# A change to a kernel

A Trainium2 kernel in Tile. Each change is traced through the code before it is run; then its result is given, and at the end why.

## The inputs

From the reference program:

~~~python
D_MODEL = 1024
BATCH = 1
SEQ = 512
DEPTH = 1
DEC_BATCH = 1
DEC_SEQ = 64
PAST_LEN = 256
CHUNK = 64
ML_HEADS = 4
ML_DHEAD = D_MODEL // ML_HEADS
ML_WIDTH = ML_HEADS * ML_DHEAD
CONV_W = 4
ATT_HEADS = 16
ATT_DHEAD = D_MODEL // ATT_HEADS
ATT_WIDTH = ATT_HEADS * ATT_DHEAD
BAND_CHUNKS = 8
MAX_REL = 128
D_FF = ((8 * D_MODEL) // 3 + 127) // 128 * 128
ALPHA = (2.0 * DEPTH) ** 0.25
BETA = (8.0 * DEPTH) ** -0.25
LN_EPS = 1e-5
NEG_INF = -1e30
SEG_SIZES = (ML_WIDTH,) * 4 + (ML_HEADS,) * 2 + (ATT_WIDTH,) * 3 + (D_MODEL,) * 2
SPLIT_IDX = [int(s) for s in np.cumsum(SEG_SIZES)[:-1]]
IN_WIDTH = int(sum(SEG_SIZES))
kernel_name = 'hybrid_streaming_mlstm_bandattn_step'
~~~

The reference program's inputs, by name, type and shape:

~~~text
x_prompt: float32 [1, 512, 1024]
x_sample: float32 [1, 64, 1024]
state_ml_conv: float32 [1, 1, 3, 2048]
state_ml_C: float32 [1, 1, 4, 256, 256]
state_ml_n: float32 [1, 1, 4, 256]
state_ml_m: float32 [1, 1, 4]
cache_att_k: float32 [1, 1, 256, 16, 64]
cache_att_v: float32 [1, 1, 256, 16, 64]
w_in: float32 [1, 1024, 9224]
b_ml_i: float32 [1, 4]
b_ml_f: float32 [1, 4]
ml_conv_w: float32 [1, 4, 2048]
ml_conv_b: float32 [1, 2048]
ml_norm_g: float32 [1, 1024]
att_rel_bias: float32 [1, 16, 257]
w_ml_proj: float32 [1, 1024, 1024]
w_att_proj: float32 [1, 1024, 1024]
w_out: float32 [1, 1024, 1024]
ffn1_w_gu: float32 [1, 1024, 5632]
ffn1_w_down: float32 [1, 2816, 1024]
ffn2_w_gu: float32 [1, 1024, 5632]
ffn2_w_down: float32 [1, 2816, 1024]
ln1_g: float32 [1, 1024]
ln1_b: float32 [1, 1024]
ln2_g: float32 [1, 1024]
ln2_b: float32 [1, 1024]
ln3_g: float32 [1, 1024]
ln3_b: float32 [1, 1024]
~~~

## The kernel

This version passes the check below. Parts that the changes do not touch are left out, as marked.

~~~python
import heapq
from collections import deque
from contextlib import ExitStack, nullcontext
import concourse.bass as bass
import concourse.tile as tile
from concourse import mybir
from concourse.masks import make_identity
from concourse._compat import with_exitstack
F32 = mybir.dt.float32
F32R = mybir.dt.float32r
I32 = mybir.dt.int32
AF = mybir.ActivationFunctionType
ALU = mybir.AluOpType
PSUM = bass.MemoryType.PSUM
P = 128
NP_ = 512
NS = 64
T = NP_ + NS
D = 1024
KT = D // P
FF = 2816
FT = FF // P
# ... lines 23 to 26 left out
ALPHA = 2.0 ** 0.25
EPS = 1e-5
# ... lines 29 to 35 left out
class Order:
# ... lines 37 to 46 left out
    def pop(self):
        t, _, fn = heapq.heappop(self.heap)
        self.now = max(self.now, t)
        fn()
    def tick(self):
        while self.heap and self.heap[0][0] <= self.now and self.ready <= self.now:
            t = self.now
            self.pop()
# ... lines 55 to 60 left out
    def force(self, cond):
        while not cond():
            if self.heap:
                self.pop()
            elif next(self.bg[0][1], self) is self:
                self.bg.popleft()
    def drain(self):
        while self.heap:
            self.pop()
@with_exitstack
def tile_layer(ctx: ExitStack, tc: tile.TileContext, ins, outs):
    nc = tc.nc
    PE, ACT, DVE, POOL, SP = nc.tensor, nc.scalar, nc.vector, nc.gpsimd, nc.sync
# ... lines 74 to 78 left out
    wpool = ctx.enter_context(tc.tile_pool(name="wpool", bufs=2))
    slots = ctx.enter_context(tc.tile_pool(name="slots", bufs=24))
# ... lines 81 to 90 left out
    def nm(s):
        uid[0] += 1
        return f"{s}_{uid[0]}"
    def slot(dt, pool=None, tag="s", **kw):
        return (pool or slots).tile([P, T], dt, tag=tag, name=nm(tag), **kw)
# ... lines 96 to 110 left out
        mm(ps, wh, xl, False, False)
        mm(ps, wl, xh, False, stop)
    def transpose(out, in_, idn):
        PE.transpose(out, in_, idn)
        od.now += 110
    def act(out, in_, func=AF.Copy, **kw):
        return ACT.activation(out, in_, func, **kw)
    def tt(out, a, b, op, eng=None):
        return (eng or DVE).tensor_tensor(out, a, b, op=op)
    def stt(out, a, s, b, op0, op1):
        return DVE.scalar_tensor_tensor(out=out, in0=a, scalar=s, in1=b, op0=op0, op1=op1)
    def ts(out, a, s1, s2, op0, op1=None, eng=None):
        kw = {} if op1 is None else {"op1": op1}
        return (eng or DVE).tensor_scalar(out=out, in0=a, scalar1=s1, scalar2=s2, op0=op0, **kw)
    def pround(out, in_):
        return ts(out, in_, 1.0, 0.0, ALU.mult, ALU.add, eng=POOL)
    def blank(out, like, behind=None):
        with tc.issue_after(behind.ins) if behind is not None else nullcontext():
            ts(out, like, 0.0, 0.0, ALU.mult, ALU.add, eng=POOL)
    NWB = 4
    HOT = 300
    WARM = 8
    LAST = {1: 5, 2: 5}
# ... lines 134 to 140 stand in the diff
        | {("ap", j) for j in range(KT)} | {("gu2", 1, 1)}
    FILL = ((), (), (), (60, 61, 62))
    EARLY = [("gu2", 0, 0), ("gu2", 0, 1), ("gu2", 1, 0)]
    EARLY1 = []
    GR = 2150
    L_MEAN, L_STATS, L_SUMS, L_SPREAD = 300, 1440, 1300, 2300
    L_JOINT = 3200
    plan = []
    wst = {"dma": 0, "conv": 0, "taken": 0, "used": 0, "stop": 0}
    raws, parts = {}, {}
    k0a, added = [], {}
    class Stays:
        def __init__(self, tiles):
            self.tiles = tiles
        def __getitem__(self, key):
            a = key[1].start
            return self.tiles[a // 512][:, a % 512:a % 512 + P]
    class Pieces(Stays):
        def __getitem__(self, key):
            a, b = key[1].start, key[1].stop
            return self.tiles[a // 512][:, a % 512:a % 512 + b - a]
    def stay(c, raw):
        n = plan[c][1].shape[1]
        pieces = []
        for a in range(0, n, 512):
            m = min(512, n - a)
            hi, lo = stay_room.pop(0)()
            act(hi[:, :m], raw[:, a:a + m])
            tt(lo[:, :m], raw[:, a:a + m], f(hi[:, :m]), ALU.subtract)
            pieces.append((hi, lo))
        parts[c] = kept[plan[c][0]] = tuple(Stays(t) for t in zip(*pieces))
    stay_room = []
    def add_lo(lo, hi, src):
        act(lo, f(hi), scale=-1.0)
        return POOL.dma_start(lo, src, accum_op=ALU.add)
    def early(pool, key, group):
        c = [k for k, _ in plan].index(key)
        raw = wpool.tile([P, 1024], F32, tag="wr", name=nm("wr"), bufs=2)
        SP.dma_start(raw, plan[c][1])
        hi, lo = parts[c] = tuple(pool.tile([P, 1024], F32R, tag=t, name=nm(t), bufs=len(group)) for t in ("eh", "el"))
        act(hi, raw)
        add_lo(lo, hi, plan[c][1])
    ds = {}
    def split_ds(c):
        name, j, what = plan[c][0]
        hi = wpool.tile([P, 1024], F32R, tag="wh", name=nm("wh"), bufs=NWB)
        lo = wpool.tile([P, 1024], F32R, tag="wl", name=nm("wl"), bufs=NWB)
        if c in raws:
            ds["a" if what == "a" else "u"] = raws.pop(c)
        r1, r2 = ds.get("a"), ds.get("u")
        def put(a, t, behind=None):
            n = t.shape[1]
            ds["hi"] = act(hi[:, a:a + n], t)
# ... lines 194 to 200 stand in the diff
                q = ds["q"] = [room() for _ in range(2)]
                ds["r"] = [room() for _ in range(2)] if j else [q[1]] * 2
                for i in range(2):
                    tt(q[i], (r1[:, 512:], r2[:, :512])[i], r2[:, 512:], ALU.add)
                for i in range(2):
                    put(512 * i, q[i])
            elif what == "t":
                q = ds.pop("q")[1]
                for i, r in enumerate(ds.pop("r")):
                    tt(r, q, r1[:, 512 * (1 - i):512 * (2 - i)], ALU.add)
                    q = r
                    put(512 * i, r)
                del ds["a"]
            else:
                put(0, ds.pop("u")[:, :512])
        elif what == "t":
            q = ds["q"] = ds["room"]()
            tt(q, r2[:, :512], r2[:, 512:], ALU.add)
            tt(r2[:, 512:], r1[:, 512:], r2[:, 512:], ALU.add)
            for i in range(2):
                r = r1[:, 512 * (1 - i):512 * (2 - i)]
                tt(r, q, r, ALU.add)
                q = r
                put(512 * i, r)
            ds["t", j] = ds["hi"]
        elif what == "u":
            put(0, r2[:, 512:])
# ... lines 228 to 234 stand in the diff
    def pump(limit=2):
        while True:
            c = wst["conv"]
            if wst["dma"] < len(plan) and plan[wst["dma"]][0] in EARLY + EARLY1:
                wst["dma"] += 1
                continue
            if c < len(plan) and plan[c][0] in EARLY + EARLY1:
                if c not in parts:
                    return
                wst["conv"] += 1
                continue
            if wst["dma"] < min(len(plan), c + 2):
                i = wst["dma"]
                if plan[i][0][0][:2] == "ds" and plan[i][0][2] in ("tb" if plan[i][0][0] == "dsap" else "ub"):
# ... lines 249 to 258 stand in the diff
                wst["dma"] += 1
                continue
            if c < wst["stop"] and plan[c][0][0][:2] == "ds" and plan[c][0][2] == "b" and plan[c][0][0] != "dsap" and not ds.get("go"):
                return
            if c < wst["stop"] and plan[c][0][0][:2] == "ds" and c < wst["taken"] + 4 and wst["used"] < NWB:
                split_ds(c)
                wst["used"] += 1
                wst["conv"] += 1
                continue
            if c < wst["stop"] and plan[c][0][0][:2] != "ds" and c < wst["taken"] + limit and wst["used"] < NWB:
                raw = raws.pop(c)
                n = plan[c][1].shape[1]
                if plan[c][0] in STAY:
                    stay(c, raw)
                    wst["conv"] += 1
                    continue
                hi = wpool.tile([P, 1024], F32R, tag="wh", name=nm("wh"), bufs=NWB)
                if plan[c][0] == "if":
                    r3 = raw[:, :n].rearrange("p (k c) -> p k c", c=64)
                    h3 = hi.rearrange("p (k c) -> p k c", c=P)
                    act(h3[:, :, 0:64], r3)
                    tt(h3[:, :, 64:128], r3, f(h3[:, :, 0:64]), ALU.subtract)
                    parts[c] = (hi, None)
                else:
                    lo = wpool.tile([P, 1024], F32R, tag="wl", name=nm("wl"), bufs=NWB)
                    step = n if plan[c][0] not in PIECES else 512
                    for a in range(0, n, step):
                        step = min(step, n - a)
                        front = k0a[0] if plan[c][0] == ("in", 42) else wst["sq"] if plan[c][0] == ("in", 48) else None
                        with tc.issue_after(front.ins) if front is not None else nullcontext():
                            act(hi[:, a:a + step], raw[:, a:a + step])
                        if plan[c][0] in ADDED:
                            added[plan[c][0]] = add_lo(lo[:, :n], hi[:, :n], plan[c][1])
                            continue
                        before = wst.pop("behind", None)
                        with tc.issue_after(before.ins) if before is not None else nullcontext():
                            wst["lo"] = tt(lo[:, a:a + step], raw[:, a:a + step], f(hi[:, a:a + step]), ALU.subtract)
                    parts[c] = (hi, lo)
                wst["used"] += 1
                wst["conv"] += 1
                continue
            return
    def take(key):
        c = wst["taken"]
        assert plan[c][0] == key, (plan[c][0], key)
        wst["taken"] += 1
        if wst["conv"] <= c:
# ... lines 306 to 309 left out
    def done(c):
        del parts[c]
        wst["used"] -= plan[c][0] not in EARLY + EARLY1 and plan[c][0] not in STAY
# ... lines 313 to 327 left out
    def gemm(tiles, xs, cbs, passes=NORMAL, tags=None):
        ids = {}
        pss = {}
        last = {}
        for p, (tl, _) in enumerate(passes):
            for t in tl:
                last[t] = p
        for p, (tl, hl) in enumerate(passes):
            nch = len(tiles[tl[0]])
            for c in range(nch):
# ... lines 338 to 359 left out
                for t in tl:
                    if last[t] == p and not isinstance(ids[t, c], tuple):
# ... lines 362 to 365 left out
    def joined(keys, xs, cbs):
        pss = {(t, hf): bank("mm" if t == 0 else "aux")[:, :HALVES[hf][1]] for t in range(2) for hf in range(2)}
        last = len(DC) - 1
        for c, ts_ in [(c, (0, 1)) for c in range(last)] + [(last, (0,)), (last, (1,))]:
            ids = {t: take(keys[t][c]) for t in ts_}
            k0, nk = DC[c]
            for i in range(nk):
                ww = slice(i * P, (i + 1) * P)
                st, sp = k0 + i == 0, c == last and i == nk - 1
                for t in ts_:
                    wh, wl = parts[ids[t]]
                    for hf in range(2):
                        xh, xl = xs.get(k0 + i, hf)
                        mm(pss[t, hf], wh[:, ww], hs(xh, hf), st, False)
                        mm(pss[t, hf], wh[:, ww], hs(xl, hf), False, False)
                        mm(pss[t, hf], wl[:, ww], hs(xh, hf), False, sp)
                        od.tick()
            for t in ts_:
                done(ids[t])
                if c == last:
                    for hf in range(2):
                        cbs[t](hf, pss[t, hf])
    def one(key):
        return [[(key, (0, KT))]]
    w_in = ins["w_in"]
    DC = ((0, 8), (8, 8), (16, 6))
    DS = (2, 4, 6)
    DL = 6
    CF = {5: (2,), 6: (0, 2), 7: (0, 2)}
    stops = []
    def plan_ffn(n):
        for j in range(CL[n]):
            for e in range(2):
# ... lines 399 to 405 stand in the diff
        for j, c, *again in order:
            if str(c)[0] in "atub":
                g = 1 - len(c) // 2
                k = f"ds{n}" if g else f"dsf{n}"
                plan.append(((k, j, c[0]), ins[f"w_dn{n}"][j + (c[0] == "t")][:, g * KT * P:(g + 1) * KT * P] if c[0] in "at" else None))
                continue
            k0, nk = DC[c]
            plan.append(((f"dn{n}", j, c, *again), ins[f"w_dn{n}"][j][:, k0 * P:(k0 + nk) * P]))
        stops.append(len(plan))
    def plan_in(cols_):
        for c in cols_:
            plan.append((("in", c), w_in[c]))
    plan_ffn(1)
    plan_in((48, 40, 32))
    plan.append(("if", ins["w_if"]))
    plan_in((59,))
    stops.append(len(plan))
    for j in range(1, KT):
        plan_in((*((49,) if j == 1 else ()), 40 + j, 32 + j))
    plan_in((*range(64, 70), 58))
    for j in range(0, KT, 2):
        a, b = ins["w_ap"][j], ins["w_ap"][j + 1]
        plan += [(("dsap", j, x), w) for x, w in (("a", a), ("u", b), ("b", b[:, :512]), ("t", None))]
# ... lines 429 to 431 left out
    plan += [(("mp", j), ins["w_mp"][j]) for j in range(KT)]
    plan += [(("o", j), ins["w_o"][j]) for j in range(KT)]
    plan_ffn(2)
    stops.append(len(plan))
    wst["stop"] = stops[0]
    X = Act([(slot(F32R), slot(F32R)) for _ in range(KT)])
# ... lines 438 to 440 left out
    xr = [slot(F32) for _ in range(KT)]
    for c in range(3):
        parts[c] = tuple(wpool.tile([P, 1024], F32R, tag=t, name=nm(t), bufs=NWB) for t in ("wh", "wl"))
    wst["dma"] = wst["conv"] = wst["used"] = 3
# ... lines 445 to 448 left out
    for k0 in range(0, KT, 2):
# ... lines 450 to 455 left out
        SP.dma_start(w0[:, 1, ww], ins["w_gu1"][FT, :, ww])
# ... lines 457 to 463 left out
    POOL.memset(one_, 1.0)
# ... lines 465 to 468 left out
    POOL.memset(mhalf, -0.5)
    ones_d = const.tile([P, P], F32, name="ones_d")
    POOL.memset(ones_d, 1.0 / D)
    onec = const.tile([P, 1], F32, name="onec")
    POOL.memset(onec, 1.0 / D)
# ... lines 474 to 476 left out
    for _ in range(WARM):
        PE.matmul(idle[:, 0:P], one_, one_, start=True, stop=True)
    def split_x(hf, k):
        hi, lo = X.p[k]
        a = ACT.activation(hs(hi, hf), hs(xr[k], hf), AF.Copy)
        wst["behind"] = tt(hs(lo, hf), hs(xr[k], hf), hs(f(hi), hf), ALU.subtract)
        return a
    prev = None
    for k0 in range(0, KT, 2):
        ww = slice(k0 * P, (k0 + 2) * P)
        for c in (0, 1, 2):
            hi, lo = parts[c]
            with tc.issue_after(prev.ins) if prev is not None else nullcontext():
                prev = ACT.activation(hi[:, ww], w0[:, c, ww], AF.Copy)
            tt(lo[:, ww], w0[:, c, ww], f(hi)[:, ww], ALU.subtract)
            if c < 2:
                with tc.issue_after(prev.ins):
                    prev = split_x(0, k0 + c)
    for k in range(KT):
        split_x(1, k)
    with tc.issue_after(prev.ins):
        act(ones_r, one_, scale=1.0 / P)
    first.close()
    def rsqrt_cols(pool, v, n, tag):
        y = pool.tile([P, n], F32, tag=tag, name=nm(tag))
        return y, POOL.tensor_tensor(y, v, mhalf[:, :n], op=ALU.pow)
    class Norm:
        def __init__(self, xs, scale, eps, gi, final=None, keep=False, away=None):
# ... lines 505 to 507 left out
            lp = self.lp = self.stack.enter_context(tc.tile_pool(name=nm("ln"), bufs=1, reuse_waits="tile"))
# ... lines 509 to 536 left out
        def collect(self, j, hf, ps):
# ... lines 538 to 547 left out
            else:
# ... lines 549 to 554 left out
                if j < KT - 1 and (self.away is None or j + 1 not in DS):
# ... lines 556 to 561 left out
        def take(self, j, cc, ps, op, last=False):
            d = self.d[j][:, cc]
            self.taken = tt(d, d, ps, op)
            if last:
# ... lines 566 to 571 left out
        def shift(self, hf, dh):
# ... lines 573 to 584 left out
            if self.away is not None and hf == 1:
                for j in range(2, DL):
                    later(600 if j < 4 else 12000, lambda j=j: self.whole(j))
        def moments(self, j, hf, dh):
# ... lines 589 to 595 left out
            last = tt(s2, s2, sq, ALU.add)
            if j == KT - 1 and self.away is not None:
                wst["behind"] = last
# ... lines 599 to 605 left out
        def stats(self, hf):
# ... lines 607 to 611 left out
            with tc.high_priority(offset=HOT):
# ... lines 613 to 615 left out
                if not hf and self.gi != 1:
                    wst["sq"] = square
                    stops.pop(0)
                    wst["stop"] = stops[0]
# ... lines 620 to 642 left out
        def rows(self):
            self.gb = [slot(F32)[:, :512] for _ in range(4)]
            for i, t in enumerate(self.gb):
                with tc.issue_after(wst["load"].ins):
                    SP.dma_start(t, ins["ln3"][:, i * 512:(i + 1) * 512])
        def turned(self, hf, dh, sq):
# ... lines 649 to 662 left out
            with tc.high_priority(offset=HOT):
                m = self.lp.tile([P, 3], F32, tag="m2", name=nm("m"), bufs=2)
                act(m[:, :nb], st[:, 0:nb])
                rs, _ = self.rsqrt(hf, st)
            z = {}
            for q in range(2):
                for b in range(nb):
                    z[b, q] = slot(F32)[:, :512]
                    last = stt(z[b, q], pts[b, q], m[:, b:b + 1], self.gb[q], ALU.subtract, ALU.mult)
            with tc.issue_after(last.ins):
# ... lines 673 to 686 left out
        def apply(self, j, hf, rb):
# ... lines 688 to 695 left out
            if self.final is None:
# ... lines 697 to 699 left out
                if self.keep:
                    with tc.issue_after(self.rounded.ins) if self.rounded is not None else nullcontext():
# ... lines 702 to 720 left out
    class Combos:
# ... lines 722 to 724 left out
        def tile(self):
            self.n += 1
            return slot(F32R, self.pool, "tx", bufs=self.nx) if self.n <= self.nx else slot(F32R)
        @hot(70)
        def put(self, n, i, ka, kb, room, behind=None):
            t, hi, lo = self.sums[2 * i + n], room(), room()
            act(hi, t)
            if n and i < 3:
                add_lo(lo, hi, t)
            else:
                with tc.issue_after(behind.ins) if behind is not None else nullcontext():
                    self.lo = tt(lo, t, f(hi), ALU.subtract)
            a, b = slice(0, HT_), slice(HT_, T)
            d = self.b.setdefault(i, {})
            d[ka], d[kb] = (hi[:, a], lo[:, a]), (hi[:, b], lo[:, b])
        def add(self, i):
            r1, r2 = self.raw[4 + i], self.raw[i]
            a, b = slice(0, HT_), slice(HT_, T)
            u, v = self.sums[2 * i], self.sums[2 * i + 1]
            tt(u[:, a], r1[:, a], r1[:, b], ALU.subtract)
            stt(v[:, a], u[:, a], -1.0, r2[:, b], ALU.mult, ALU.subtract)
            tt(u[:, b], r2[:, b], r1[:, b], ALU.subtract)
            return stt(v[:, b], v[:, a], -1.0, r2[:, a], ALU.mult, ALU.subtract)
        @hot(80)
        def make(self, middle):
            a, b = slice(0, HT_), slice(HT_, T)
            after = None
            for n, (ka, kb) in ((1, ("t2", "t4")), (0, ("t1", "t3"))):
                for i in range(4):
                    t, hi, lo = self.sums[2 * i + n], self.tile(), self.tile()
                    with tc.issue_after(after.ins) if after is not None else nullcontext():
                        last = ACT.activation(hi, t, AF.Copy)
                        if n or i < 2:
                            add_lo(lo, hi, t)
# ... lines 759 to 762 left out
                if n:
                    with tc.issue_after(last.ins):
                        after = middle()
# ... lines 766 to 771 left out
    def seven(name, j, blocks, X, Y, Z, step, own=False):
        ids = {}
        def product(ps, what, half, xk, start, stop):
            for w in "aubt" if name == "dsap" else "atub":
# ... lines 776 to 785 left out
        own = own or name == "dsap"
        product(X, "a", 1, "b11", True, False)
        ds["x1"] = step(1)
        ds["go"] = True
# ... lines 790 to 805 left out
    class Inner(Combos):
        def __init__(self, xs, raw):
            super().__init__(xs, raw, {})
        def tile(self):
            return slot(F32R)
        def part(self, i):
# ... lines 812 to 815 left out
            for n, (ka, kb) in ((1, ("t2", "t4")), (0, ("t1", "t3"))):
                t, hi, lo = self.sums.pop(2 * i + n), self.tile(), self.tile()
                act(hi, t)
                add_lo(lo, hi, t)
# ... lines 820 to 825 left out
    class Units:
# ... lines 827 to 833 left out
        def load(self, j):
# ... lines 835 to 839 left out
        def parts(self, src, small=False):
# ... lines 841 to 844 left out
                hi, lo = (wpool.tile([P, 1024], F32R, tag=t, name=nm(t), bufs=NWB) for t in ("wh", "wl"))
            self.last = ACT.activation(hi, src, AF.Copy)
            self.lo = tt(lo, src, f(hi), ALU.subtract)
            return [(hi[:, a:a + 512], lo[:, a:a + 512]) for a in range(0, n, 512)]
        @hot(30)
        def lead(self, j, pool=None):
# ... lines 851 to 853 left out
            add_lo(lo, hi, self.srcs[j][0])
            self.p[j] = {k: (hi[:, a:a + 512], lo[:, a:a + 512]) for k, a in (("a12", 0), ("a11", 512))}
        @hot(30)
        def prep(self, j, what):
# ... lines 858 to 872 left out
            elif what == "u":
                p["s3"], p["s1"] = self.parts(self.ws.pop(j)[0].rearrange("p a c -> p (a c)"))
# ... lines 875 to 877 left out
            return getattr(self, "last", None)
        def product(self, ps, j, wk, xk, start, last):
            wh, wl = self.p[j].pop(wk)
            for i in range(4):
                ww = slice(i * P, (i + 1) * P)
                xh, xl = self.x.b[i][xk]
                for a, b, lst in ((wh, xh, False), (wh, xl, False), (wl, xh, i == 3)):
                    mm(ps, a[:, ww], b, start and i == 0 and a is wh and b is xh, lst and last,
# ... lines 886 to 902 left out
        def run(self, tail):
            cur = ahead = None
            for j in self.js + [None]:
# ... lines 906 to 918 left out
                if j == self.js[0]:
                    with tc.issue_after((self.first or self.lo).ins):
                        after = self.prep(j, "u")
                    with tc.issue_after((self.last_sum or after).ins):
                        self.prep(j, "b")
                    ahead = self.begin(j + 1, "aux")
                with tc.issue_after(self.lo.ins):
# ... lines 926 to 945 left out
        def finish(self, u):
# ... lines 947 to 952 left out
            self.load(j + 3)
# ... lines 954 to 957 left out
    class GateUp(Units):
        def __init__(self, n, j0, hr, pool, wp, combos):
            w = ins[f"w_gu{n}"]
            super().__init__([(w[j], w[FT + j]) for j in range(FT)], j0, pool, wp, combos)
            self.hr = hr
        def outputs(self, u):
            h = u["h"] = self.hr.tile([P, T], F32, tag="h", name=nm("h"), bufs=FT + 1)
# ... lines 965 to 974 left out
    class Columns(Units):
# ... lines 976 to 978 left out
        def outputs(self, u):
            u["o"] = [slot(F32, self.out, "st", bufs=8) for _ in range(2)]
# ... lines 981 to 990 left out
    class Hidden(Act):
        def __init__(self, raw, pools):
            super().__init__()
            self.raw, self.pools, self.prev = raw, pools, (None, None)
        def upto(self, k):
            while len(self.p) <= min(k, FT - 1):
                j = len(self.p)
                pool, tag, n = self.pools[(j >= NH0) + (j >= NH1) + (j >= FT // 2)]
                hi, lo = (pool.tile([P, T], F32R, tag=tag, name=nm(tag), bufs=n) for _ in range(2))
                a, b = self.prev
                with tc.issue_after(a.ins) if j else nullcontext():
                    a = ACT.activation(hi, self.raw[j], AF.Copy)
                with tc.issue_after(b.ins) if j else nullcontext():
                    b = tt(lo, self.raw[j], f(hi), ALU.subtract)
                self.prev = a, b
                self.p.append((hi, lo))
        def get(self, k, hf):
            self.upto(k + 4)
            return self.p[k]
    def down_plain(n, t, hp, tile_banks, cs=(2,)):
        for c in cs:
            id_ = take((f"dn{n}", t, c))
# ... lines 1013 to 1023 left out
    def down_unit(name, n, j, blocks, ln, hp, before=False, after=(), last=(False, False), more=None):
        A, B = slice(0, HT_), slice(HT_, T)
        if before:
            V, W = bank()[:, :HT_], bank()[:, :HT_]
            down_plain(n, j + 1, hp, ((V, A, True), (W, B, True)))
        X, Y, Z = bank("mm")[:, :HT_], bank("aux")[:, :HT_], bank("mm")[:, :HT_]
        def step(n_):
            r = None
            if n_ in (1, 3):
                cc = (A, B)[n_ // 2]
                ln.take(j, cc, X, ALU.add)
                if before:
                    with tc.issue_after(ln.taken.ins):
                        ln.take(j + 1, cc, (V, W)[n_ // 2], ALU.add)
                r = ln.taken
            elif n_ in (2, 6) and not after:
                ln.take(j, (A, B)[n_ // 4], Y if n_ == 2 else Z, ALU.add, last[0])
            elif n_ in (4, 5, 7):
                ln.take(j + 1, A if n_ == 7 else B, Z if n_ == 4 else X, ALU.subtract, last[1] and n_ != 4)
            if more is not None:
                more(n_)
            return r
        seven(name, j, blocks, X, Y, Z, step, not after)
        if after:
            down_plain(n, j, hp, ((Y, A, False), (Z, B, False)), after)
            for ps, cc in ((Y, A), (Z, B)):
                ln.take(j, cc, ps, ALU.add)
    def down_tile(n, j, hp, ln, last):
        cs = (slice(0, HT_), slice(HT_, T))
        ps = [bank()[:, :HT_] for _ in cs]
        down_plain(n, j, hp, [(p, cc, True) for p, cc in zip(ps, cs)])
        for p, cc in zip(ps, cs):
            ln.take(j, cc, p, ALU.add, last)
    XD = [away("xd") for _ in range(KT)]
    def ffn(xs, n, gi, raw, final=None, prev=None):
        hh = {}
        with tc.tile_pool(name=nm("hr"), bufs=FT, side="right", reuse_waits="tile") as hr, \
                tc.tile_pool(name=nm("h0"), bufs=2 * NH0, side="right", reuse_waits="tile") as h0, ExitStack() as wstack:
            lastact = []
            SD = [[away(s) for s in ("sh", "sl")] for _ in range(8)]
            def gate_cb(j):
                def cb(hf, ps):
                    if j not in hh:
                        hh[j] = hr.tile([P, T], F32, tag="h", name=nm("h"), bufs=FT + 1)
                    lastact[:] = [ACT.activation(hs(hh[j], hf), ps, AF.Silu)]
                return cb
            def up_cb(j):
                def cb(hf, ps):
                    with tc.issue_after(wst["lo"].ins) if prev is None and j == 0 else nullcontext():
# ... lines 1073 to 1076 left out
            combos = Combos(xs, raw, [hr.tile([P, T], F32, tag="h", name=nm("h"), bufs=FT + 1) for _ in range(8)])
            j0 = CL[n]
            un = GateUp(n, j0, hr, None, None, combos)
            def weights():
                un.wp = wstack.enter_context(tc.tile_pool(name=nm("sw"), bufs=1, side="right", reuse_waits="tile"))
                un.load(j0)
                un.load(j0 + 1)
            if prev is None:
                for i in range(4):
                    with tc.issue_after(wst["behind"].ins):
                        combos.last = wst["behind"] = combos.add(i)
# ... lines 1088 to 1090 left out
            else:
# ... lines 1092 to 1095 left out
                for i in range(4):
                    combos.last = combos.add(i)
                for i in range(4):
                    combos.put(1, i, "t2", "t4", lambda: slot(F32R))
                estack.close()
                prev.close()
            with wstack, tc.tile_pool(name=nm("st"), bufs=1, side="right", reuse_waits="tile") as un.tp, \
                    tc.tile_pool(name=nm("sx"), bufs=1, side="right", reuse_waits="tile") as sx:
                combos.pool = un.pool = sx
                hp_ = Hidden(hh, [(h0, "h0", 2 * NH0), None, None, (hr, "h", FT + 1)])
                def fore():
                    a_, b_ = slice(0, HT_), slice(HT_, T)
                    def part(k, t, hi):
                        act(hi, f(t))
                        SP.dma_start(SD[k][0], f(hi))
                        last = tt(t, f(t), f(hi), ALU.subtract)
                        SP.dma_start(SD[k][1], f(t))
                        return last
                    for i in range(4):
                        r1, r2 = hh[4 + i], hh[i]
                        u, hu, v, hv = (hr.tile([P, T], F32R, tag="h", name=nm("su"), bufs=FT + 1) for _ in range(4))
                        yield tt(f(u[:, a_]), r1[:, a_], r1[:, b_], ALU.subtract)
                        yield stt(f(v[:, a_]), f(u[:, a_]), -1.0, r2[:, b_], ALU.mult, ALU.subtract)
                        yield tt(f(u[:, b_]), r2[:, b_], r1[:, b_], ALU.subtract)
                        yield stt(f(v[:, b_]), f(v[:, a_]), -1.0, r2[:, a_], ALU.mult, ALU.subtract)
# ... lines 1121 to 1123 left out
                def aside():
                    if len(hh) > 8:
                        with tc.issue_after(un.lo.ins):
                            next(forth, None)
                un.aside = aside
                def hr_done(j, h, last):
                    hh[j] = h
                    if j == 8:
                        with tc.issue_after(last.ins):
                            hp_.upto(NH0 - 1)
                un.hr_done = hr_done
                def middle():
                    with tc.issue_after(lastact[0].ins):
                        return un.prep(j0, "a")
                if prev is None:
                    combos.make(middle)
                    gemm([key(1, 1)], xs, [up_cb(1)])
                    with tc.issue_after(combos.last.ins):
                        un.prep(j0, "s")
                    un.prep(j0, "t")
                else:
                    with tc.issue_after(combos.last.ins):
                        un.prep(j0, "s")
                    un.prep(j0, "t")
                    for i in range(4):
                        combos.put(0, i, "t1", "t3", combos.tile, un.lo)
                    combos.rest()
                un.load(j0 + 2)
                def tail():
                    stops.pop(0)
                    wst["stop"] = stops[0]
                    pump(2)
                un.run(tail)
            if final is not None:
                HALVES[:], BLOCKS[:] = HALVES_[1], BLOCKS_[1]
            n1, n2 = 2 * (NH1 - NH0), FT - 2 * NH1
            with tc.tile_pool(name=nm("h1"), bufs=n1, side="right", reuse_waits="tile") as h1, \
                    tc.tile_pool(name=nm("hc"), bufs=n2, side="right", reuse_waits="tile") as hc:
                hp_.pools[1:3] = (h1, "hb", n1), (hc, "hc", n2)
                hp_.upto(7)
                ln = Norm(xs, 2.0 * ALPHA, 4.0 * EPS, gi, final, keep=final is None,
                          away=[ins["xT"][:, k] for k in range(KT)] if prev is None else XD)
                with tc.issue_after(wst["load"].ins):
                    for j in range(DL):
                        ln.fetch(j, SP)
                inner = Inner(hp_, [hh[k] for k in range(8, 16)])
                for i in range(4):
                    later(9000 + 2200 * i, lambda i=i: inner.part(i))
                ds["room"] = lambda: hr.tile([P, T], F32, tag="h", name=nm("q"), bufs=FT + 1)[:, :512]
                joined([[(f"dn{n}", j, c) for c in range(3)] for j in range(2)], hp_, [ln.cb(j) for j in range(2)])
                od.force(lambda: len(inner.b) == 4)
                inner.rest()
                def stay_tiles(pool, tag, k):
# ... lines 1177 to 1184 stand in the diff
                with tc.issue_after(ln.taken.ins):
                    for j in (DL, DL + 1):
                        ln.whole(j)
                down_unit(f"ds{n}", n, 4, inner.b, ln, hp_)
# ... lines 1189 to 1201 stand in the diff
                    (h1, l1), (h2, l2) = hp_.p[4 + i], hp_.p[i]
# ... lines 1203 to 1209 stand in the diff
                    gemm([[((f"dn{n}", j, c) + (1,) * hl[0], DC[c]) for c in CF[j]]], hp_, [ln.cb(j)], (((0,), hl),))
        return ln
    ln1 = ffn(X, 1, 0, xr)
    H = ln1.out
    gstack = ExitStack()
    gp = gstack.enter_context(tc.tile_pool(name="gate", bufs=1, side="right", reuse_waits="tile"))
    mr = gp.tile([P, T + 66], F32R, name="mr")
    sel = gp.tile([P, 4], F32R, name="sel")
    scol = gp.tile([4, 8], F32, name="scol")
    tcol = gp.tile([P, 5, 16], F32, name="tcol")
    tstack = ExitStack()
    tp = tstack.enter_context(tc.tile_pool(name="gtmp", bufs=1, side="right", reuse_waits="tile"))
    rows = tp.tile([P, T], F32, name="rows")
    mw = tp.tile([64, T + 66], F32, name="mw")
    mrow, wd = mw[0:4, 0:T], mw[0:4, T:]
    li, fx, t2, t3 = (tp.tile([4, T], F32, name=s) for s in ("li", "fx", "t2", "t3"))
    t1 = rows[0:4, :]
    z4 = gp.tile([4, 1], F32, name="z4")
    SP.dma_start(scol[:, 0:4], ins["gcol"])
    POOL.memset(z4, 0.0)
    POOL.memset(rows, 0.0)
    POOL.memset(mw, 0.0)
# ... lines 1232 to 1235 left out
    POOL.memset(tcol[:, 4, :], 1.0)
    scales = tp.tile([P, 4, 4], F32, name="scales")
    POOL.memset(scales, 1.0)
    POOL.memset(scales[:, 1, :], 1.0 / 16)
# ... lines 1240 to 1252 left out
    def gate_rows():
        with tc.issue_after(un.last_sum.ins):
# ... lines 1255 to 1302 left out
    OT = []
    apool = [None]
    NK = T + NPAST
    def out_cb(t, key, j):
        def cb(hf, ps):
            with tc.issue_after(k0a[0].ins) if j == 1 and key == "v" else nullcontext():
# ... lines 1309 to 1312 left out
    def att_qkv(j):
        ap_ = apool[0]
        st = {}
        def bias():
# ... lines 1317 to 1320 left out
            def mask():
                for e in range(2):
                    POOL.memset(G[0:64, e, 448:512], NEG)
            later(4000, mask)
        vc = vcs[j % 2]
        if j == 0:
            st["G"], vp, kp = G0, vp0, kp0
            with tc.issue_after(combos.last.ins):
                for e in range(2):
                    POOL.memset(G0[e][0:64, 448:512], NEG)
# ... lines 1331 to 1336 left out
        def v_past():
            for b in range(2):
                with tc.issue_after(added["in", 42].ins) if j < 2 else nullcontext():
                    pround(vc[:, 5 + b, :, 0:64], vp4[:, b])
                tt(vc[:, 5 + b, :, 64:128], vp4[:, b], f(vc[:, 5 + b, :, 0:64]), ALU.subtract, POOL)
# ... lines 1342 to 1371 left out
        def dup(src, c0, n, e):
# ... lines 1373 to 1376 left out
            if n == T:
                new[e] = pround(h_[r, cc], src[r])
                if j == 0:
                    k0a[:] = [act(h_[o, cc], src[r])]
                else:
                    POOL.dma_start(h_[o, cc], h_[r, cc])
                tt(l_[r, cc], src[r], f(h_[r, cc]), ALU.subtract)
                if j == 0:
                    DVE.tensor_copy(l_[o, cc], f(l_[r, cc]))
                else:
                    POOL.dma_start(l_[o, cc], l_[r, cc])
            else:
                with tc.issue_after(new[1].ins):
                    pround(h_[r, cc], src[r])
                    if j:
                        POOL.dma_start(h_[o, cc], h_[r, cc])
                    else:
                        pround(h_[o, cc], src[r])
                    tt(l_[r, cc], src[r], f(h_[r, cc]), ALU.subtract, POOL)
                    if j:
                        POOL.dma_start(l_[o, cc], l_[r, cc])
# ... lines 1398 to 1423 left out
    def att_core(j, st):
# ... lines 1425 to 1477 left out
        def score_s():
# ... lines 1479 to 1487 left out
            POOL.memset(sc[:, 320:384], 0.0)
# ... lines 1489 to 1524 left out
    combos = Combos(H, ln1.d, [slot(F32, stp, "st", bufs=8) for _ in range(8)], NX_IN)
    GD = {c: away("gd") for c in (0, 1, 2, 3, 6, 7)}
    VD, OD = [away("vd") for _ in range(KT)], [away("od") for _ in range(KT)]
# ... lines 1528 to 1530 left out
    def keep_o(c, tiles):
        for e in range(2):
            last = act(tiles[e], tiles[e], AF.Sigmoid)
            SP.dma_start(OD[c + e], tiles[e])
        if c == 0:
            with tc.issue_after(last.ins):
# ... lines 1537 to 1552 left out
    un.load(0)
    un.load(1)
# ... lines 1555 to 1561 left out
    for i in range(4):
        combos.last = combos.add(i)
# ... lines 1564 to 1566 left out
    G0 = [slot(F32)[:, 0:512] for _ in range(2)]
# ... lines 1568 to 1571 left out
    with tc.tile_pool(name="cx", bufs=1, side="right", reuse_waits="tile") as cx:
# ... lines 1573 to 1575 left out
        def room():
            free[0] -= 1
            return slot(F32R) if free[0] >= 0 else combos.tile()
        for i in range(4):
            combos.put(1, i, "t2", "t4", room)
        with tc.issue_after(combos.last.ins):
            un.prep(0, "s")
        un.prep(0, "t")
        for i in range(4):
            combos.put(0, i, "t1", "t3", room, un.lo)
# ... lines 1586 to 1588 left out
        un.load(2)
        def tail():
            stops.pop(0)
            wst["stop"] = stops[0]
# ... lines 1593 to 1605 left out
    vcs = [apool[0].tile([P, 7, 2, P], F32R, name=nm("vc")) for _ in range(2)]
# ... lines 1607 to 1618 left out
    DK = [dram.tile([P, DW], F32, name=nm("dk")) for _ in range(4)]
    dkstack, sgd = ExitStack(), []
    def decay_rows(h):
# ... lines 1622 to 1630 left out
        def factors(b):
# ... lines 1632 to 1634 left out
            with tc.issue_after(sgd[-1].ins):
                act(d, Mb[:w, s0:s0 + n], AF.Exp, scale=-1.0, bias=tcol[:w, b, h:h + 1])
            POOL.affine_select(out=d[:, 0:w], in_=d[:, 0:w], pattern=[[1, w]], compare_op=ALU.is_ge, fill=0.0,
                               base=0, channel_multiplier=-1)
            if b == 4:
                with tc.issue_after(sgd[-1].ins):
# ... lines 1641 to 1645 left out
    for j in range(KT):
# ... lines 1647 to 1652 left out
        if j == 3:
# ... lines 1654 to 1663 left out
            def os_split():
# ... lines 1665 to 1674 left out
                for i in range(4):
                    r1, r2 = OT[4 + i], OT[i]
# ... lines 1677 to 1679 left out
                    tt(r1[:, a], r1[:, a], r1[:, b], ALU.subtract)
                    tt(r1[:, b], r2[:, b], r1[:, b], ALU.subtract)
                    stt(r2[:, b], r1[:, a], -1.0, r2[:, b], ALU.mult, ALU.subtract)
                    stt(r2[:, a], r2[:, b], -1.0, r2[:, a], ALU.mult, ALU.subtract)
# ... lines 1684 to 1697 left out
            OB = [{} for _ in range(4)]
# ... lines 1699 to 1706 left out
    MD = [away("md") for _ in range(KT)]
    def ap_pair(j):
# ... lines 1709 to 1729 left out
        seven("dsap", j, OB, X, Y, Z, step)
# ... lines 1731 to 1741 left out
    hp = hstack.enter_context(tc.tile_pool(name="hp", bufs=8, reuse_waits="tile"))
    HF = []
    mstack = ExitStack()
    mp = mstack.enter_context(tc.tile_pool(name="ml", bufs=1, reuse_waits="tile"))
# ... lines 1746 to 1748 left out
    W4 = [mp.tile([P, NS], F32R, name=nm("W4")) for _ in range(2)]
    hf_ = mp.tile([P, 5, 258], F32, name="hf")
    POOL.memset(hf_[NS:P, 4, :], 0.0)
# ... lines 1752 to 1754 left out
    POOL.memset(zero, 0.0)
# ... lines 1756 to 1761 left out
    POOL.memset(R[:, 0:3], 0.0)
    def conv_start(ct):
        def cb(hf, ps):
# ... lines 1765 to 1768 left out
            else:
# ... lines 1770 to 1772 left out
                POOL.tensor_copy(conv_st[:, ct, 0:3], R[:, 512:515])
                POOL.tensor_copy(conv_st[:, ct, 3:6], R[:, 579:582])
        return cb
    def conv_rest(ct, scale, room, tail=None):
# ... lines 1777 to 1781 left out
        hi, lo = room(), room()
# ... lines 1783 to 1785 left out
        def fin():
            rounded[0] = act(hi, q, scale=scale)
            later(1040, lambda: stt(lo, q, scale, f(hi), ALU.mult, ALU.subtract))
            if tail is not None:
                POOL.tensor_copy(tail, q[:, NP_:])
        later(2800, fin)
        return q, hi, lo
    def turn5(src, sink):
        for b0, nb in ((0, 4), (4, 1)):
            w = P if b0 < 4 else NS
            ps = bank()
            for b in range(nb):
                a = (b0 + b) * P
                transpose(ps[:w, b * P:(b + 1) * P], src[:, a:a + w], ident)
# ... lines 1800 to 1808 left out
    def ml_kq(h):
        st = {"k": [], "q": [], "og": [slot(F32, hp, "og") for _ in range(2)]}
# ... lines 1811 to 1851 left out
        for e in range(2):
# ... lines 1853 to 1855 left out
            _, hi, lo = conv_rest(ct, 1.0, lambda: slot(F32R, mp, "qk", bufs=4), qtail[:, e, :])
# ... lines 1857 to 1859 left out
    def ml_decay(h, st):
# ... lines 1861 to 1866 left out
        c0, c0v = st.pop("c0", None) or load_c0(h)
# ... lines 1868 to 1874 left out
        def carry_parts():
            with tc.issue_after(rounded[0].ins) if h == 0 else nullcontext():
# ... lines 1877 to 1911 left out
    def ml_late(h, st):
        W, (c0, ch, cl), wdb, qs_ = st["W"], st["C"], st["wdb"], st["qs"]
        mv = mp.tile([P, 5, 2], F32, tag="mv", name=nm("mv"))
        dn = mp.tile([P, 5, 2], F32, tag="dn", name=nm("dn"))
        cf = mp.tile([P, 2, 258], F32, tag="cf", name=nm("cf"))
        cfh, cfl = (mp.tile([P, 2, 258], F32R, tag=t, name=nm(t)) for t in ("cfh", "cfl"))
        hc_ = mp.tile([P, 2, 258], F32, tag="hc", name=nm("hc"))
# ... lines 1919 to 1975 left out
        def norm():
            den, emt = hf_[:, :, 256], tcol[:, :, 8 + h]
            r, v = dn[:, :, 0], dn[:, :, 1]
# ... lines 1979 to 1985 left out
            rs, _ = rsqrt_cols(mp, var, 5, "mrs")
            tt(rs, rs, r, ALU.mult)
            stt(v, mv[:, :, 0], -1.0, rs, ALU.mult, ALU.mult)
            for b in range(5):
                w = P if b < 4 else NS
                if b % 2:
                    act(hf_[:w, b, 0:256], hf_[:w, b, 0:256], AF.Identity, bias=dn[:w, b, 1:2], scale=rs[:w, b:b + 1])
# ... lines 1993 to 2007 left out
        def start():
            POOL.memset(mv, 0.0)
# ... lines 2010 to 2064 left out
    def mp_cb(j):
        def cb(hf, ps):
# ... lines 2067 to 2069 left out
            tt(m, m, s, ALU.add, POOL)
# ... lines 2071 to 2095 left out
def kernel(**inputs):
# ... lines 2097 to 2111 left out
    for i in range(3):
        cols[:, C_LN + 16 * i:C_LN + 16 * i + 8] = colvec(a[f"ln{i + 1}_g"][0])
        cols[:, C_LN + 16 * i + 8:C_LN + 16 * i + 16] = colvec(a[f"ln{i + 1}_b"][0])
# ... lines 2115 to 2148 left out
    feed, ins = {}, {}
    for k, v in arrays.items():
        feed[f"in_{k}"] = v
        ins[k] = nc.dram_tensor(f"in_{k}", v.shape, mybir.dt.from_np(v.dtype), kind="ExternalInput").ap()
# ... lines 2153 to 2156 left out
    o = {k: np.asarray(r[f"out_{k}"]) for k, _ in _OUTS}
# ... lines 2158 to 2172 left out
~~~

## The check

Each version is built for the chip and then run in the instruction-level simulator with its race detector on. The run must end, and the outputs must be finite and agree with the reference within bounds. A version can fail by a data race, a semaphore race, a deadlock, NaN or inf, wrong values, a read of memory that it has not written, or a refusal by the build. The simulator fills memory that was never written with NaN and refuses most reads of bytes that still belong to an earlier tile. Tile gives a tile its slot at its first write; tiles of one tag take their slots in the order in which the code first writes them, while other ready work may be reordered; a deadlock over slots is found when the kernel is built.

## Change 1, to the kernel above

~~~diff
--- before.py
+++ after.py
@@ -134,7 +134,7 @@
     CL = {1: 2, 2: 2}
     NX, NX_IN = 10, 11
     NH0, NH1 = 1, 6
-    PIECES = {("in", 48), ("in", 40), ("in", 32), ("dn1", 3, 2), ("dn2", 3, 2)}
+    PIECES = {("in", 48), ("in", 40), ("in", 32), *((f"dn{n}", j, 2) for n in (1, 2) for j in (2, 3, 4))}
     STAY = {(f"dn{n}", j, c) for n in (1, 2) for j in (6, 7) for c in (0, 2)}
     kept = {}
     ADDED = {("in", c + j) for c in (32, 40) for j in range(2, KT)} | {("in", c) for c in (*range(8), *range(10, 16), *range(56, 59), *range(60, 72))} \
@@ -194,7 +194,11 @@
             with tc.issue_after(behind.ins) if behind is not None else nullcontext():
                 tt(lo[:, a:a + n], t, f(hi[:, a:a + n]), ALU.subtract)
         if what == "a":
-            put(0, r1)
+            if name == "dsap":
+                put(0, r1)
+            else:
+                act(hi, r1)
+                add_lo(lo, hi, plan[c][1])
         elif name == "dsap":
             if what == "u":
                 room = lambda: (slot(F32, opool[0], "o") if j else slot(F32))[:, :512]
@@ -228,7 +232,8 @@
             put(512, ds.pop("q"))
             del ds["a"]
         else:
-            put(0, ds.pop("u")[:, :512], ds.pop("x1", None))
+            act(hi[:, :512], ds.pop("u")[:, :512])
+            add_lo(lo[:, :512], hi[:, :512], plan[c - 2][1][:, :512])
             ds["go"] = False
         parts[c] = (hi, lo)
     @hot(30)
@@ -249,10 +254,11 @@
                     wst["dma"] += 1
                     continue
                 src = plan[i][1]
-                if plan[i][0][0][:2] == "dn" and plan[i][0][1:] == (3, 2):
-                    raws[i] = Pieces([slot(F32)[:, :512], slot(F32)[:, :512]])
-                    for a in (0, 512):
-                        wst["load"] = SP.dma_start(raws[i][:, a:min(a + 512, 768)], src[:, a:min(a + 512, 768)])
+                if plan[i][0] in PIECES and plan[i][0][0] != "in":
+                    with tc.issue_after(ds["t", DL].ins):
+                        raws[i] = Pieces([ds["pieces"](), ds["pieces"]()])
+                        for a in (0, 512):
+                            wst["load"] = SP.dma_start(raws[i][:, a:min(a + 512, 768)], src[:, a:min(a + 512, 768)])
                 else:
                     raws[i] = wpool.tile([P, 1024], F32, tag="wr", name=nm("wr"), bufs=2)
                     wst["load"] = SP.dma_start(raws[i][:, :src.shape[1]], src)
@@ -399,7 +405,7 @@
                 plan.append(((f"gu{n}", j, e), ins[f"w_gu{n}"][e * FT + j]))
         stops.append(len(plan))
         order = [(j, c) for c in range(3) for j in range(2)]
-        order += [(3, 2)] + [(2, x) for x in "atub"] + [(2, 2)] + [(4, x) for x in "atub"] + [(6, x) for x in "atub"] + [(4, 2)]
+        order += [(j, x) for j in DS for x in "atub"] + [(j, 2) for j in (2, 3, 4)]
         order += [(j, x + "0") for j in (2, 4) for x in "atub"]
         order += [(j, c) for j in range(LAST[n], KT) for c in CF[j]]
         order += [(LAST[n], c, 1) for c in CF[LAST[n]]]
@@ -1177,8 +1183,9 @@
                     return lambda: tuple(slot(F32R) if k is None else pool.tile([P, T], F32R, tag=tag, name=nm(tag), bufs=k)
                                          for _ in range(2))
                 kept.clear()
-                stay_room[:] = [stay_tiles(hc, "hc", n2)] * 3 + [stay_tiles(slots, "s", None)] * 4 + [stay_tiles(hr, "h", FT + 1)]
-                down_unit(f"ds{n}", n, 2, inner.b, ln, hp_, before=True, after=(2,))
+                stay_room[:] = [stay_tiles(slots, "s", None)] * 4 + [stay_tiles(hr, "h", FT + 1)] * 4
+                ds["pieces"] = lambda: hr.tile([P, T], F32, tag="h", name=nm("wc"), bufs=FT + 1)[:, :512]
+                down_unit(f"ds{n}", n, 2, inner.b, ln, hp_)
                 with tc.issue_after(ds["t", 2].ins):
                     for j in (DL, DL + 1):
                         ln.fetch(j, ACT)
@@ -1189,13 +1196,14 @@
                 fb = [{} for _ in range(4)]
                 def more(m):
                     a, b = slice(0, HT_), slice(HT_, T)
-                    if m in (1, 5):
-                        e = int(m == 1)
+                    if m in (5, 6):
+                        e = int(m == 5)
                         for i in range(4):
-                            hi, lo = (hr.tile([P, T], F32R, tag="h", name=nm("fr"), bufs=FT + 1) if e else slot(F32R)
-                                      for _ in range(2))
-                            POOL.dma_start(hi, SD[2 * i + e][0])
-                            POOL.dma_start(lo, SD[2 * i + e][1])
+                            hi, lo = (slot(F32R) if e else hc.tile([P, T], F32R, tag="hc", name=nm("fr"), bufs=n2) if i < 3
+                                      else hr.tile([P, T], F32R, tag="h", name=nm("fr"), bufs=FT + 1) for _ in range(2))
+                            with tc.issue_after(ds["t", DL].ins):
+                                POOL.dma_start(hi, SD[2 * i + e][0])
+                                POOL.dma_start(lo, SD[2 * i + e][1])
                             ka, kb = ("t2", "t4") if e else ("t1", "t3")
                             fb[i][ka], fb[i][kb] = (hi[:, a], lo[:, a]), (hi[:, b], lo[:, b])
                 for i in range(4):
@@ -1203,7 +1211,8 @@
                     a, b = slice(0, HT_), slice(HT_, T)
                     fb[i].update(b11=(h1[:, a], l1[:, a]), b21=(h2[:, a], l2[:, a]), b22=(h2[:, b], l2[:, b]))
                 down_unit(f"ds{n}", n, DL, inner.b, ln, hp_, more=more)
-                down_tile(n, 4, hp_, ln, False)
+                for j in (2, 3, 4):
+                    down_tile(n, j, hp_, ln, False)
                 down_unit(f"dsf{n}", n, 2, fb, ln, hp_, last=(True, True))
                 down_unit(f"dsf{n}", n, 4, fb, ln, hp_, last=(True, False))
                 for j, hl in [(j, (hf,)) for hf in (0, 1) for j in range(LAST[n], KT)]:
~~~

### Trace

1. Hunks in order.
 - PIECES now holds `("dn{n}", j, 2)` for j = 2, 3, 4.
 - `split_ds` "a": outside "dsap", `act(hi, r1)` plus `add_lo` from `plan[c][1]` (tags wh/wl).
 - "b": `act(hi[:, :512])` plus `add_lo` from `plan[c - 2][1][:, :512]`.
 - `pump`: dn pieces move from `slot(F32)` to `ds["pieces"]()` (hr, tag "h"), inside `issue_after(ds["t", DL].ins)`.
 - Plan order: units 2, 4, 6, then chunks (2,2), (3,2), (4,2).
 - `stay_room`: 4 pairs in slots, 4 in hr. Unit 2 loses `before` and `after`.
 - `more`: steps 5 and 6; fr tiles in slots, hc and hr.
 - `down_tile` runs for 2, 3, 4.

2. Does the plan order match the takes? The plan gives joined (0..2 by 0..1), then a,t,u,b for 2, 4 and 6, then chunk 2 of 2, 3 and 4, then a0,t0,u0,b0 for 2 and 4. The code runs `down_unit` 2, 4, DL = 6, then `down_tile` 2, 3, 4, then dsf 2, 4. `seven` takes "atub" outside dsap, and `down_plain` has `cs=(2,)`. The asserts in `take` hold.

3. Does each row tile still get every product once? Row tiles 2 and 3 get the inner chunk from ds unit 2, chunk 2 from `down_tile`, and chunk 0 from dsf unit 2. Tile 4 is as before, and tile 5 keeps `CF[5]`. With `after=()`, `n_ in (2, 6) and not after` now fires for j = 2, so Y and Z go to row tile 2 as they do for unit 4. The V/W adds for row 3 become the tile's ADD. dsf still carries the last flags. The sum is complete.

4. Is `plan[c - 2]` the right source? In a,t,u,b the index of b minus 2 is t. `ds.pop("u")` is raw t, which is `w_dn[j+1]`. Of r2, the "t" branch rewrites only `r2[:, 512:]` in place, so `r2[:, :512]` still equals DRAM columns 0..511 of that block. hi rounds it; lo = -hi + the same DRAM values. For dsf the plan entry already holds the g = 0 slice. For "a", `act(hi, r1)` is traced before t changes r1, and `plan[c][1]` is r1's source. Both match.

5. Is the accumulating DMA legal and ordered? It is issued from POOL; the Trainium skill's DMA page allows accumulate and cast there only. Its warning is about another access to the same bytes in flight. The only other writer of lo is the preceding ACT instruction, and readers come through the tile, so Tile places the waits. Both sides are 512 wide for b and 1024 for a.

6. `x1` is no longer popped for b. It stays in the dictionary and is overwritten by the next `ds["x1"] = step(1)`; no tile is read from it. `ds["go"] = False` still follows b.

7. Does `ds["t", DL]` exist at the first piece load? Piece i loads only when `i < c + 2`, so c is at least the index of (6,b), and (6,t) and (6,u) are converted. `ds["t", j] = ds["hi"]` ran with j = 6. For n = 2 the key is renewed in the same way. `ds["pieces"]` is set before unit 2, long before this point.

8. Piece shapes: n = 6·128 = 768. Loads cover 0:512 and 512:768, the latter into the second tile at 0:256. Conversion with step 512 reads 0:512, then step = min(512, 256) reads 512:768. All bytes read were loaded.

9. Hr count (tag "h", 23 slots). Hidden tiles 11..21 hold 22 and q holds one. Before unit 6's "go", piece (2,2) asks for two tiles: one follows q, the other needs a release. b11 comes from hidden 12..15, eight hr tiles, whose last use is unit 6's first product. Could that product wait on the piece? Its weights a were loaded earlier, and (2,2) is consumed only after unit 6. SP stalls without holding the product. Then 9 places serve at most 6 piece tiles and 2 fr tiles.

10. Later counts. hr: hidden 16..21 give 12, fr 2, stay 8, q 1 = 23 exactly. The old total was 12 + 8 + 2 + 1 = 23. hc (10): hidden 6 and 7 take 4, fr for i < 3 takes 6 = 10, after hidden 8..10 leave. STAY gives 2 pieces for each of four keys, 8 pairs: four in slots, four in hr. The fr slots demand at step 5 is again 8, as it was for the other half.

11. Could the POOL fr loads block unit 6? At step 6 they may wait for b21/b22 releases. All of unit 6's a,t,u,b weights, including b's `add_lo`, are traced before step 5, because b converts right after "go". Product 7 therefore needs nothing queued behind fr. The middle of `seven` is left out, so the exact release step is not visible.

12. Are fr values right? e = 1 still reads `SD[2i+1]` into t2/t4 and e = 0 reads `SD[2i]` into t1/t3; both run before the dsf units. The placement and the steps changed, not the values.

13. Does the shorter unit 2 disturb `later(12000, ... self.whole(j))` for rows 4 and 5? Removed work is 2·2·6·3 = 72 matmuls, roughly 8.6 µs at 288 columns. Unit 2 is 84 matmuls, about 10.1 µs, and unit 4's first take follows 12 more, near 11.5 µs after joined. If `shift` starts from row 0's callback, 36 matmuls earlier (about 4.3 µs), `whole(4)` comes near 7.7 µs plus its delay. `whole`, the call of `shift` and the clock step are left out, so a late call remains possible but is not shown.

14. Removing V/W frees two PSUM tiles, and each `down_tile` uses two from `bank()` that its `ln.take` calls drain. No new overlap.

15. Forecast: no certain fault. The riskiest new access is the second hr tile of piece (2,2), closed by b11's last use in unit 6. The residual risk is the timed `whole` call of step 13 and the exactly full pools. A pass is the likelier result.

Verdict before the run: it passes the check (chance of passing: 73 in 100).

### Result

The version deadlocked.

~~~text
DeadlockException: Deadlock detected!
Tile fr_602_3973 (needed by I-3975, InstDMACopy from kernel.py::1205) is waiting for a slot of tag 'hc' of pool 'hc_445' (bufs=10); all of that tag's slots are held by hc_456_3103, hc_457_3104, hc_458_3107, hc_459_3108, hc_480_3193, hc_481_3194, hc_482_3209, hc_483_3210, hc_484_3225, hc_485_3226.
Tile h_542_3488 (needed by I-3490, InstTensorTensor from kernel.py::119) is waiting for a slot of tag 'h' of pool 'hr_40' (bufs=23); all of that tag's slots are held by h_432_2932, h_492_3257, h_493_3258, h_500_3289, h_501_3290, h_508_3317, h_509_3318, h_516_3349, h_517_3350, h_524_3381, h_525_3382, h_526_3397, h_527_3398, h_528_3413, h_529_3414, h_530_3429, h_531_3430, h_532_3445, h_533_3446, h_534_3461, h_535_3462, h_541_3487, q_540_3475.
Tile wh_543_3526 (needed by I-3528, InstActivation from kernel.py::117) is waiting for a slot of tag 'wh' of pool 'wpool' (bufs=4); all of that tag's slots are held by wh_502_3296, wh_505_3302, wh_536_3468, wh_538_3473.
Tile s_594_3944 (needed by I-3946, InstDMACopy from kernel.py::1205) is waiting for a slot of tag 's' of pool 'slots' (bufs=24); all of that tag's slots are held by s_464_3117, s_465_3119, s_466_3121, s_467_3123, s_468_3125, s_469_3127, s_488_3238, s_489_3239, s_490_3243, s_491_3244, s_496_3276, s_497_3277, s_498_3281, s_499_3282, s_512_3330, s_513_3331, s_514_3335, s_515_3336, s_520_3368, s_521_3369, s_522_3373, s_523_3374, s_566_3722, s_567_3724.
Tile wr_557_3634 (needed by I-3635, InstDMACopy from kernel.py::264) is waiting for a slot of tag 'wr' of pool 'wpool' (bufs=2); all of that tag's slots are held by wr_507_3306, wr_545_3532.
If the tiles on a line above must be live at the same time, raise bufs= for their tag or give some of them another tag.
  line 2163, in kernel: with tile.TileContext(nc) as tc:
~~~

## Trying a fix

The 'h' line is the first fault. Tile h_542 is the lo, written at line 119, of hidden pair 21, whose hi is h_541. The 23 holders are the ten pairs 11 to 20, h_541, h_432 (likely the raw of pair 21, which that same subtraction must still read) and q_540, the scratch of unit 2's "t". The plan used to put (3, 2) before unit 2, so with `NWB = 4` the joined chunks (0, 2) and (1, 2), then (3, 2) and "a" filled the conversion places. The new `order` lets "t" be the fourth, and `ds["room"]()` comes before `upto(21)`. Then 22 hidden tiles, the raw and q need 24 places. The 'wh', 'wr', 's' and 'hc' waits are later work, likely held up behind it. The repair must trace pair 21 before the first q. `ds["room"]` serves both values of n and keeps the new order.

~~~diff
--- before.py
+++ after.py
@@ -1176,5 +1176,8 @@
                 for i in range(4):
                     later(9000 + 2200 * i, lambda i=i: inner.part(i))
-                ds["room"] = lambda: hr.tile([P, T], F32, tag="h", name=nm("q"), bufs=FT + 1)[:, :512]
+                def q_room():
+                    hp_.upto(FT - 1)
+                    return hr.tile([P, T], F32, tag="h", name=nm("q"), bufs=FT + 1)[:, :512]
+                ds["room"] = q_room
                 joined([[(f"dn{n}", j, c) for c in range(3)] for j in range(2)], hp_, [ln.cb(j) for j in range(2)])
                 od.force(lambda: len(inner.b) == 4)
~~~

Pair 21 now takes its two places before q: 20 + 2 + 1 raw = 23. Once its subtraction has read the raw, q takes that place, 22 + 1 = 23. Later calls of `upto` do nothing, and the values do not change. The pair is traced only about one k step earlier. What remains is what this deadlock may have hidden: the exactly full slots and hc at the fr loads, the piece tiles in hr, and the timed `whole` calls. Chance of passing: 70 in 100.

The patched version passed the check.

The run confirms the order: with pair 21 traced before q the build finishes and the check passes; the patched version was not run on a chip. The patch cures the fault for both n and gives up only the later first writes of pair 21. The cause says "The 'wh', 'wr', 's' and 'hc' waits are later work"; the 'wh' wait is part of the cycle. "The repair must trace pair 21" is too strong: holding back "t" would also do.

## Why change 1 failed

The count of 24 in the first try is right, but a full pool alone is no deadlock; what closes the cycle is who frees q. After "t" has read it, q is still kept for `put(512, ds.pop("q"))` in the "u" conversion. That conversion waits for a `wh` slot, and the four are held, likely by chunks (0,2) and (1,2) and by "a" and "t". Chunk (0,2)'s `wh` slot is freed only after its matmuls that read Hidden 21, whose lo waits for q's slot.

The deciding rule is the stated one of the builder: a slot is given at the first write, and tiles of one tag are first written in code order. Traced first, the last lo waits for nothing that q holds; once it has read its raw tile, q can take that slot. Before the change the place of (3,2) in the plan protected these lines, with no explicit order between q and the last Hidden pair.

On a chip. The build stops while the instructions are being ordered, so no program exists and nothing reaches a chip.

The trace in hindsight. Step 9 went wrong: "Hidden tiles 11..21 hold 22 and q holds one." The sum of 23 assumed that all Hidden tiles were written before q, and left out the raw tile still to be read by `b = tt(lo, self.raw[j], f(hi), ALU.subtract)`. The step counted only from unit 6 on and did not visit the moment at which "t" of unit 2 is converted.

The printed limits allow that early conversion. With six joined chunks numbered 0 to 5, taking chunk 4 sets taken to 5. "a" is then 6 and "t" is 7, both below `wst["taken"] + 4` = 9, with two places of `NWB` free. `get` only calls `self.upto(k + 4)`, so Hidden 21 appears at k = 17, after the chunk is taken. The lines of `take` that decide when `pump` runs are left out, so the limits alone do not fix the moment; the running numbers in the message, q_540 before h_541, show that q was traced first.

Step 2 checked that the takes match the plan, but not how far conversion runs ahead. Step 10's sum concerns a later moment, when every raw tile has been read, so it could not show this deadlock. Step 15 named the second hr tile of piece (2,2) as the riskiest access, while the fault lay earlier, at q of unit 2. The pass of the patched version shows that the full pools of step 10 and the timed call of step 13 did not fail this check.

To carry over. When a change reorders a weight plan that is converted ahead under a slot limit, rerun the limit by hand and list, at each new tile's first write, which source tiles of the same tag are still unread. A pool full to the last slot must be counted at that moment, not only afterwards. Then ask of each holder whether its last reader waits, through slots of other tags too, for the new tile.
